# A change to a kernel

A Trainium2 kernel in raw Bass. Each change is traced through the code before it is run; then its result is given, and at the end why.

## The inputs

From the reference program:

~~~python
D_MODEL = 1024
BATCH = 1
SEQ = 512
DEPTH = 2
F32 = jnp.float32
N_BRANCH = 4
ROPE_THETA = 500000.0
NORM_EPS = 1e-6
Q_BLOCK = 128
NEG_INF = -1e30
GDN_HEADS = 4
GDN_DK = 64
GDN_DV = 64
GDN_CONV = 4
GDN_CHUNK = 64
MLA_HEADS = 4
MLA_Q_LORA = 256
MLA_KV_LORA = 128
MLA_NOPE = 64
MLA_ROPE = 32
MLA_DV = 64
RWKV_HEADS = 4
RWKV_DH = 64
RWKV_DECAY_LORA = 64
RWKV_AAA_LORA = 64
RWKV_GATE_LORA = 128
RWKV_GN_EPS = 64e-5
DSA_HEADS = 4
DSA_DH = 64
IDX_HEADS = 8
IDX_DH = 64
IDX_TOPK_MAX = 256
D_FF = 4 * D_MODEL
GDN_QKV = 2 * GDN_HEADS * GDN_DK + GDN_HEADS * GDN_DV
GDN_SPLITS = (GDN_QKV, GDN_HEADS, GDN_HEADS, GDN_HEADS * GDN_DV)
MLA_SPLITS = (MLA_Q_LORA, MLA_KV_LORA, MLA_ROPE)
RWKV_W = RWKV_HEADS * RWKV_DH
RWKV_SPLITS = (RWKV_W, RWKV_W, RWKV_W, RWKV_DECAY_LORA, RWKV_AAA_LORA, RWKV_GATE_LORA)
DSA_W = DSA_HEADS * DSA_DH
DSA_SPLITS = (IDX_HEADS * IDX_DH, IDX_DH, IDX_HEADS, DSA_W, DSA_W, DSA_W)
GATE_SPLITS = (D_MODEL,) * N_BRANCH
~~~

The reference program's inputs, by name, type and shape:

~~~text
x: float32 [1, 512, 1024]
positions: int32 [1, 512]
mix_norm_g: float32 [2, 1024]
w_in: float32 [2, 1024, 7920]
gdn_conv_w: float32 [2, 4, 768]
gdn_a_log: float32 [2, 4]
gdn_dt_bias: float32 [2, 4]
gdn_norm_g: float32 [2, 64]
mla_q_norm_g: float32 [2, 256]
mla_kv_norm_g: float32 [2, 128]
mla_w_uq: float32 [2, 256, 384]
mla_w_ukv: float32 [2, 128, 512]
rwkv_mu: float32 [2, 1024]
rwkv_w0: float32 [2, 256]
rwkv_w_w2: float32 [2, 64, 256]
rwkv_a0: float32 [2, 256]
rwkv_w_a2: float32 [2, 64, 256]
rwkv_w_g2: float32 [2, 128, 256]
rwkv_k_k: float32 [2, 256]
rwkv_k_a: float32 [2, 256]
rwkv_r_k: float32 [2, 4, 64]
rwkv_ln_w: float32 [2, 256]
rwkv_ln_b: float32 [2, 256]
w_out_gdn: float32 [2, 256, 1024]
w_out_mla: float32 [2, 256, 1024]
w_out_rwkv: float32 [2, 256, 1024]
w_out_dsa: float32 [2, 256, 1024]
w_o: float32 [2, 1024, 1024]
mlp_norm_g: float32 [2, 1024]
w_up: float32 [2, 1024, 4096]
w_down: float32 [2, 4096, 1024]
final_norm_g: float32 [1024]
~~~

## The kernel

This version passes the check below. Parts that the changes do not touch are left out, as marked.

~~~python
from contextlib import ExitStack
import numpy as np
import concourse.bass as bass
from concourse import mybir
ALU = mybir.AluOpType
ACT = mybir.ActivationFunctionType
F32 = mybir.dt.float32
F32R = mybir.dt.float32r
I32 = mybir.dt.int32
AX_X = mybir.AxisListType.X
P = 128
T = 512
D = 1024
L = 2
KT = D // P
TT = T // P
C = 64
NC = T // C
H = 4
# ... lines 20 to 37 left out
QUARTERS = 4
def unit_list():
    u = [("rw", i) for i in range(8)] + [("misc", i) for i in range(2)]
    u += [("gd", i) for i in range(6)] + [("merge", 2, 0)]
# ... lines 42 to 52 stand in the diff
            u += [("up", 8 * q + i) for i in range(8)]
        if q >= 1:
            u += [("down", q - 1, i) for i in range(8)]
    return u
UNITS = unit_list()
NU = len(UNITS)
GATE_STEPS = tuple(range(1, 13))
# ... lines 60 to 109 left out
    at, cols = 0, []
# ... lines 111 to 126 left out
def build(nc, x_in, pos_in, wstream, par_in, const_in, tabs, x_dram, out):
    ctx = ExitStack()
    with ctx:
# ... lines 130 to 133 left out
        h_hi = sb("h_hi", [P, KT, T], F32R)
        h_lo = sb("h_lo", [P, KT, T], F32R)
# ... lines 136 to 148 left out
        ab = sb("ab", [P, TT, 16])
# ... lines 150 to 154 left out
        with nc.sbuf_tensor("arena", [P, AQ * T], F32) as arena:
            pass
        parts = sb("parts", [P, 4, KT, T], F32R)
        def ar(q, shape, at=0):
            n = int(np.prod(shape))
            v = arena[:, q * T + at:q * T + at + n]
            if len(shape) == 1:
                return v
            names = " ".join("abcd"[:len(shape)])
            return v.rearrange(f"p ({names}) -> p {names}", **{k: s for k, s in zip("abcd", shape)})
        xT = ar(AQ - KT, (KT, T))
        def cst(name):
            a, w = CONST[name]
            return consts[:, a:a + w]
# ... lines 169 to 174 left out
        S, per, before, key = {}, {}, {}, {}
# ... lines 176 to 185 left out
        a_full = sem("a_full")
# ... lines 187 to 199 left out
        tab_m_here = sem("tab_m_here")
        out_done = sem("out_done")
        dve_step = sem("dve_step")
# ... lines 203 to 228 left out
        def at(l, name, k):
            return l * per[key[name]] + before[name] + k
# ... lines 231 to 236 left out
            def next(self, pool, done, value=None):
                i = self.used[pool] % len(self.pools[pool])
                self.used[pool] += 1
                sem_, emptied = self.reader[pool][i]
                if value is None:
                    self.counts[key[done]] = self.counts.get(key[done], 0) + 1
                    value = self.counts[key[done]]
                self.reader[pool][i] = (S[done], value)
                return self.pools[pool][i], sem_, emptied
# ... lines 246 to 248 left out
            def next(self):
                self.n += 1
                return self.n
            def bank(self):
                return self.banks[(self.n - 1) % len(self.banks)]
        def of_parity(view, hp):
            return view.rearrange("p (k x) c -> p k x c", x=2)[:, :, hp, :]
        def quarter(i):
            return slice(i * C, (i + 1) * C)
# ... lines 258 to 270 left out
        G = dict(
            g_of=gsm[:, 4, :].unsqueeze(2).to_broadcast([P, M, C]),
            ci=mg[:, 0:6, :], zi=mg[:, 4:6, :], co=ar(31, (6, T)), z=ar(13, (2, T)), sig=ar(37, (6, T)), sq=ar(0, (4, T)), rs=ar(37, (4, T)),
            egc=ar(15, (2, T)), ers=ar(17, (2, T)), beta=ar(19, (2, T)), kb=ar(0, (2, T)), rt=ar(2, (2, T)), et=ar(4, (2, T)),
            bh=ar(21, (2, T)), vb=ar(23, (2, T)), d=ar(7, (M, C)), u=ar(37, (M, C)), arb=ar(39, (M, C)),
            e_tok=ar(15, (TT, 256)), v_tok=ar(19, (TT, 256)), b_tok=ar(17, (TT, 256)),
            x=ar(25, (M, C)), y=ar(27, (M, C)), t=ar(29, (M, C)),
            wt=ar(0, (2, T)), up=ar(4, (TT, 256)), o=ar(7, (2, T)), sq2=ar(9, (2, T)),
            g_wide=ar(41, (M * C,)), b_wide=ar(43, (M * C,)),
# ... lines 280 to 293 stand in the diff
        mg_hi, mg_lo = parts[:, 0], parts[:, 1]
        up_hi = [parts[:, 0], parts[:, 2]]
        up_lo = [parts[:, 1], parts[:, 3]]
        relu = ar(32, (2, T))
        relu2 = ar(34, (2, T))
        squares = [ar(8, (2, T)), ar(16, (2, T))]
# ... lines 300 to 302 left out
        POS = dict(i=ar(20, (T,)).bitcast(I32), f=ar(21, (T,)), ang=ar(22, (T,)), k=ar(23, (T,)), sin=ar(24, (2, T)), cos=ar(26, (2, T)),
# ... lines 304 to 306 left out
        def _(sp):
            sp.dma_start(consts[:, 0:2 * P], const_in[:, 0:2 * P]).then_inc(const_here, 16)
            for half in range(2):
                cols = slice(half * D // 2, (half + 1) * D // 2)
                sp.dma_start(xin[:, :, cols], x_in.rearrange("(t p) d -> p t d", p=P)[:, :, cols]).then_inc(x_here[half], 16)
            sp.dma_start(consts[:, 2 * P:], const_in[:, 2 * P:]).then_inc(more_here, 16)
            sp.dma_start(POS["i"], pos_in.partition_broadcast(P)).then_inc(pos_here, 16)
            for g in range(L * NU):
                l, u = divmod(g, NU)
                if g >= RING:
                    sp.wait_ge(S["split_lo"], g - RING + 1)
                sp.dma_start(ring[:, g % RING, :, :], wstream[g, :, 0:KT * P].rearrange("p (k n) -> p k n", n=P)).then_inc(w_here[g % RING], 16)
                if UNITS[u][0] == "merge":
                    n = merges_to(g)
                    if n >= OUT_RING:
                        sp.wait_ge(S["mg_done"], n - OUT_RING + 1)
                    sp.dma_start(out_ring[:, n % OUT_RING, :, :], wstream[g, :, KT * P:].rearrange("p (k n) -> p k n", n=P)).then_inc(out_here[n % OUT_RING], 16)
                if UNITS[u] == ("rw", 4):
                    if l == 0:
                        sp.wait_ge(S["x_t"], 8)
# ... lines 327 to 334 stand in the diff
                cols = slice(half * D // 2, (half + 1) * D // 2)
                sp.wait_ge(S["o_tok"], TT * (half + 1))
                sp.dma_start(out.rearrange("(t p) d -> p t d", p=P)[:, :, cols], xout[:, :, cols]).then_inc(out_done, 16)
            sp.wait_ge(out_done, 32)
        @block.gpsimd
        def _(pool):
            pool.dma_start(par[:], par_in[0]).then_inc(par_here, 16)
            for g in range(L * NU):
                l, u = divmod(g, NU)
                pool.wait_ge(S["split_hi"], g + 1)
                for half in range(2):
                    ks = slice(4 * half, 4 * half + 4)
                    raw = ring[:, g % RING, ks, :]
                    ins = nc.gpsimd.tensor_tensor(w_lo[:, g % SPLIT, ks, :], raw, w_hi[:, g % SPLIT, ks, :].bitcast(F32), ALU.subtract)
                ins.then_inc(S["split_lo"], 1)
                if g == 3:
                    for i in range(2):
                        pool.wait_ge(S["tab"], i + 1)
                        pool.dma_start(tabs[i, 0], POS["cos"][:, i, :]).then_inc(tab_out, 16)
                        pool.dma_start(tabs[i, 1], POS["sin"][:, i, :]).then_inc(tab_out, 16)
                if UNITS[u] == ("ds", 0):
# ... lines 356 to 363 stand in the diff
                    pool.dma_start(par[:], par_in[l + 1]).then_inc(par_here, 16)
        @block.tensor
        def _(pe):
# ... lines 367 to 386 left out
            def feat_group(want, l, hi, lo, pool, done, sem_name=None, k0=0):
                g = begin_unit(want, l)
                b, reader, emptied = banks.next(pool, done)
                pe.wait_ge(reader, emptied)
                split_product(g, b, hi, lo, sem_name, k0).then_inc(a_full if pool == "a" else v_full, 1)
            def mean_square(l):
# ... lines 393 to 395 left out
                mm(b[:], cst("ones"), sums[1], start=True, stop=True).then_inc(v_full, 1)
# ... lines 397 to 409 left out
            def gate(l, br, m):
                g = begin_unit(("merge", br, m), l)
                b, reader, emptied = banks.next("a", "mg_sig")
                pe.wait_ge(reader, emptied)
                split_product(g, b, h_hi, h_lo).then_inc(a_full, 1)
                return merges_to(g)
            def gates(l, br, i):
                return [gate(l, br, 2 * i), gate(l, br, 2 * i + 1)]
            def merge(l, br, slot, i, output=None):
                numbers = gates(l, br, i)
                if output:
                    pe.wait_ge(S[output], at(l, output, per[output]))
                merge_outputs(slot, numbers)
            def merge_outputs(slot, numbers):
                for j in range(2):
                    b, reader, emptied = banks.next("v", "mg_done")
                    pe.wait_ge(reader, emptied)
                    n = numbers[j]
                    pe.wait_ge(out_here[n % OUT_RING], 16 * (n // OUT_RING + 1))
                    for k in range(2):
                        ins = mm(b[:], out_ring[:, n % OUT_RING, k, :], yo[:, slot, k, :], start=k == 0, stop=k == 1)
                    ins.then_inc(v_full, 1)
# ... lines 432 to 449 left out
            def gate_pieces(l, br, i, numbers):
                for j in range(2):
                    g = begin_unit(("merge", br, 2 * i + j), l)
                    numbers.append(merges_to(g))
                    b, reader, emptied = banks.next("f", "mg_raw")
                    banks.counts["mg_sig"] += 1
                    pe.wait_ge(reader, emptied)
                    for k in range(KT):
                        mm(b[:], w_hi[:, g % SPLIT, k, :], h_hi[:, k, :], start=k == 0, stop=False)
                        mm(b[:], w_hi[:, g % SPLIT, k, :], h_lo[:, k, :], start=False, stop=False)
                        if k % 2 == 1:
                            yield
                    pe.wait_ge(S["split_lo"], g + 1)
                    for k in range(KT):
                        ins = mm(b[:], w_lo[:, g % SPLIT, k, :], h_hi[:, k, :], start=False, stop=k == KT - 1)
                        if k == 3:
                            yield
                    ins.then_inc(f_full, 1)
                    yield
# ... lines 469 to 479 left out
            def pair_matrices(lhs, rhs, x):
                b0, reader, emptied = banks.next("v", x + "_mat")
                pe.wait_ge(reader, emptied)
                b1, reader, emptied = banks.next("v", x + "_mat")
# ... lines 484 to 520 left out
            def through(l, x, V, rhs):
                pe.wait_ge(S[x + "_x"], at(l, x + "_x", 2 * len(LEVELS)))
                b0, reader, emptied = banks.next("a", x + "_wt")
                pe.wait_ge(reader, emptied)
                b1, reader, emptied = banks.next("a", x + "_wt")
# ... lines 526 to 577 left out
            def attention(l, x, q_of, k_of, fill):
                V = Dv if x == "d" else Mv
                steps = [(qt, h) for qt in range(TT) for h in range(H)]
                for i in range(len(steps) + 3):
                    if i < len(steps) and i % 2 == 0:
                        qt, h = steps[i]
                        n = (qt + 1) * P
                        b0, reader, emptied = banks.next("v", x + "_ss")
                        pe.wait_ge(reader, emptied)
                        b1, reader, emptied = banks.next("v", x + "_ss")
# ... lines 588 to 597 left out
                            ins = nc.tensor.transpose(b[:, k * P:(k + 1) * P], V["ss"][:, j % 4, k * P:(k + 1) * P], cst("ident"))
# ... lines 599 to 612 left out
            def output_transposes(l, x, qt):
                V = Dv if x == "d" else Mv
                pe.wait_ge(S[x + "_o"], at(l, x + "_o", 4 * qt + 4))
                b, reader, emptied = banks.next("a", x + "_y")
                pe.wait_ge(reader, emptied)
                for f in range(2):
                    ins = nc.tensor.transpose(b[:, f * P:(f + 1) * P], V["y"][:, qt % 2, f * P:(f + 1) * P], cst("ident"))
                ins.then_inc(a_full, 1)
# ... lines 621 to 628 left out
            for l in range(L):
# ... lines 630 to 670 left out
                numbers = [gate(l, 2, 0)]
# ... lines 672 to 679 left out
                pieces = unit_pieces(l, [("gd", 6), ("gd", 7)], "g_z")
# ... lines 681 to 684 left out
                more = [gate(l, 2, 2)]
# ... lines 686 to 702 left out
                mm(b[:, 0:M], cst("upto"), gsm[:, 4, :], start=True, stop=True).then_inc(v_full, 1)
# ... lines 704 to 706 left out
                numbers = [gate(l, 2, 6)]
# ... lines 708 to 711 left out
                numbers.append(gate(l, 2, 7))
                merge_outputs(0, numbers)
                invert(l, "g", G, lambda n: None)
                pe.wait_ge(S["g_tok"], at(l, "g_tok", 6))
# ... lines 716 to 734 stand in the diff
                    if i == 3:
                        for nm in ("dup", "dup_rot"):
                            b, reader, emptied = banks.next("v", "d_ik")
                            pe.wait_ge(reader, emptied)
                            mm(b[:], cst(nm), misc[:, 1, :], start=True, stop=True).then_inc(v_full, 1)
                    for j in () if i == 2 else (0, 1) if i == 3 else (i - 2,):
                        src = Dv["iq"][:, j, :] if j < 4 else Dv["q"][:, j - 4, :] if j < 6 else Dv["k"][:, j - 6, :]
                        b, reader, emptied = banks.next("v", "d_rot")
# ... lines 743 to 748 stand in the diff
                    pe.wait_ge(reader, emptied)
                    for t2 in range(2):
                        for f in range(2):
# ... lines 752 to 776 stand in the diff
                for k in range(2):
                    ins = mm(b[:], cst("ones"), Mv["sq"][:, k, :], start=k == 0, stop=k == 1)
                ins.then_inc(a_full, 1)
# ... lines 780 to 786 stand in the diff
                    pe.wait_ge(reader, emptied)
                    for k in range(2):
                        ins = mm(b[0:96, :], pr("uq")[:, k * 384 + h * 96:k * 384 + (h + 1) * 96], Mv["cq"][:, k, :], start=k == 0, stop=k == 1)
                    ins.then_inc(a_full, 1)
                for h in range(H):
# ... lines 792 to 804 left out
                mm(b[0:96, :], cst("rot_m")[64:96, 0:96], misc[64:96, 1, :], start=True, stop=True).then_inc(v_full, 1)
                for h in range(H):
                    b, reader, emptied = banks.next("v", "m_rot")
# ... lines 808 to 814 stand in the diff
                pe.wait_ge(S["m_v"], at(l, "m_v", 2))
                numbers = []
                pieces = gate_pieces(l, 1, 0, numbers)
                attention(l, "m", lambda h, qt: Mv["q"][0:96, h, qt * P:(qt + 1) * P],
                          lambda h, n: Mv["k"][0:96, h, 0:n], lambda i: next(pieces) if i in GATE_STEPS else None)
                more = [gate(l, 1, 2)]
# ... lines 821 to 830 stand in the diff
                    else:
                        feat_group(("wo", i), l, mg_hi, mg_lo, "v", "wo_done")
                for q in range(QUARTERS + 1):
# ... lines 834 to 858 left out
        def _(act):
# ... lines 860 to 901 left out
            def merge_sig(l, count=2):
                for _ in range(count):
                    act.wait_ge(a_full, filled.next())
                    b = filled.bank()
                    n = sigs[0]
                    if n >= GATES:
                        act.wait_ge(S["mg_done"], n - GATES + 1)
                    act_fn(sg[:, n % GATES, :], b[:], ACT.Sigmoid).then_inc(S["mg_sig"], 1)
                    sigs[0] += 1
                    split_next()
            def piecewise_sig(l, i):
                if i in (GATE_STEPS[5], GATE_STEPS[11]):
                    act.wait_ge(f_full, filled_f.next())
                    n = sigs[0] + (i == GATE_STEPS[11])
                    if n >= GATES:
                        act.wait_ge(S["mg_done"], n - GATES + 1)
                    act_fn(sg[:, n % GATES, :], filled_f.bank()[:], ACT.Copy).then_inc(S["mg_raw"], 1)
                    split_next()
            def late_sig(l, n):
                act.wait_ge(S["mg_raw"], at(l, "mg_raw", n))
                for _ in range(2):
                    n = sigs[0]
                    act_fn(sg[:, n % GATES, :], sg[:, n % GATES, :], ACT.Sigmoid).then_inc(S["mg_sig"], 1)
                    sigs[0] += 1
            units = [0]
            def split_next():
                g = units[0]
                if g < L * NU:
                    act.wait_ge(w_here[g % RING], 16 * (g // RING + 1))
                    act_fn(w_hi[:, g % SPLIT, :, :], ring[:, g % RING, :, :],
                           ACT.Copy).then_inc(S["split_hi"], 1)
                    units[0] += 1
# ... lines 934 to 944 left out
            def attention(l, x, V, slot, fill):
                steps = [(qt, h) for qt in range(TT) for h in range(H)]
                for i in range(len(steps) + 3):
                    if i < len(steps):
                        qt, h = steps[i]
                        n = (qt + 1) * P
                        act.wait_ge(S[x + "_ss"], at(l, x + "_ss", i + 1))
                        act_fn(V["ss"][:, i % 4, 0:n], V["ss"][:, i % 4, 0:n], ACT.Exp, scale=-1.0, bias=att[:, 0, i % 4:i % 4 + 1],
                               accum_out=att[:, 1, i % 4:i % 4 + 1]).then_inc(S[x + "_p"], 1)
                    if 2 <= i < len(steps) + 2:
                        j = i - 2
                        qt, h = steps[j]
                        act.wait_ge(a_full, filled.next())
                        b = filled.bank()
                        if j >= 3:
                            act.wait_ge(S[x + "_o"], at(l, x + "_o", j - 2))
                        act_fn(V["pt"][:, j % 3, 0:qt + 1, :], b[:, 0:(qt + 1) * P].rearrange("p (k n) -> p k n", n=P), ACT.Copy).then_inc(S[x + "_pt"], 1)
                    if i in OUTPUT_STEPS:
                        take_output(x, slot, OUTPUT_STEPS.index(i))
                    fill(i)
            def take_output(x, slot, qt):
                act.wait_ge(a_full, filled.next())
                b = filled.bank()
                act_fn(yo[:, slot, :, qt * P:(qt + 1) * P], b[:, 0:2 * P].rearrange("p (f n) -> p f n", n=P), ACT.Copy).then_inc(S[x + "_y"], 1)
# ... lines 969 to 981 left out
            for l in range(L):
# ... lines 983 to 1055 left out
                def conv_sigmoid(c):
                    if c in (3, 7):
                        act.wait_ge(f_full, filled_f.next())
                        act.wait_ge(S["g_conv"], at(l, "g_conv", 6))
                        act_fn(G["zi"][:, c // 4, :], filled_f.bank()[:], ACT.Copy).then_inc(S["g_z"], 1)
# ... lines 1061 to 1072 left out
                for i in range(6):
# ... lines 1074 to 1076 left out
                    dst = (G["egc"], G["ers"], G["beta"])[i // 2][:, f, :]
                    act_fn(dst, b[:], ACT.Exp if i < 4 else ACT.Copy).then_inc(S["g_feat"], 1)
# ... lines 1079 to 1086 left out
                merge_sig(l, 1)
                invert(l, "g", G, lambda n: None)
                after_inverse(l, "g", G)
                def take_first(c):
                    if c in (3, 7):
                        act.wait_ge(f_full, filled_f.next())
# ... lines 1093 to 1148 stand in the diff
                    act_fn(Mv["k"][0:64, h, :], b[0:64, :], ACT.Copy).then_inc(S["m_k"], 1)
                for half in range(2):
                    act.wait_ge(a_full, filled.next())
# ... lines 1152 to 1161 stand in the diff
                    if i > 1:
                        merge_sig(l)
                    for m in range(mg_tile, mg_tile + 2):
                        act.wait_ge(S["mg_done"], at(l, "mg_done", 24 + m + 1))
                        act_fn(mg_hi[:, m, :], mg[:, m, :], ACT.Copy).then_inc(S["mg_hi"], 1)
                    mg_tile += 2
                act.wait_ge(x_back, 16 * (l + 1))
                for m in range(8):
                    act.wait_ge(S["wo_done"], at(l, "wo_done", m + 1))
                    act_fn(h_hi[:, m, :], xT[:, m, :], ACT.Copy, scale=pr("mlp_g", m)).then_inc(S["n_hi"], 1)
                    split_next()
                    square(l, 1, m)
                for q in range(QUARTERS + 1):
                    if q < QUARTERS:
                        for i in range(8):
# ... lines 1177 to 1181 left out
                            act_fn(relu[:, n % 2, :], b[:], ACT.Relu).then_inc(S["up_relu"], 1)
# ... lines 1183 to 1192 left out
            for half in range(2):
                for t in range(TT):
                    act.wait_ge(a_full, filled.next())
                    b = filled.bank()
                    act_fn(xout[:, t, half * T:(half + 1) * T], b[:], ACT.Copy).then_inc(S["o_tok"], 1)
        @block.vector
        def _(dve):
# ... lines 1200 to 1202 left out
            def reached(name):
                name = key.get(name, name)
                counts[name] = counts.get(name, 0) + 1
                return counts[name]
            def link(ins):
                ins.then_inc(dve_step, 1)
                dve.wait_ge(dve_step, reached("step"))
            def tt(out_, a, b, op):
                link(v.tensor_tensor(out_, a, b, op))
# ... lines 1212 to 1215 left out
            MUL, ADD, SUB = ALU.mult, ALU.add, ALU.subtract
# ... lines 1217 to 1222 left out
            def norm(l, gain, parts=True):
# ... lines 1224 to 1231 left out
                for k in range(KT + 1):
                    if k < KT:
                        ins = v.scalar_tensor_tensor(mg[:, k, :], xT[:, k, :], pr(gain, k), b[:], MUL, MUL)
# ... lines 1235 to 1280 left out
            def scan(l, x, V, fill):
# ... lines 1282 to 1284 left out
                for c in range(NC):
# ... lines 1286 to 1293 left out
                    for h in range(H):
                        f, hp = divmod(h, 2)
                        hr = slice(hp * C, (hp + 1) * C)
                        ins = v.scalar_tensor_tensor(out=s_z[hr, f, hp, :], in0=s_z[hr, f, hp, :], scalar=pc[hr, f, c:c + 1],
# ... lines 1298 to 1302 left out
            def merge(l, first=False):
                for _ in range(2):
                    n = merged[0]
                    m = n % 8
                    dve.wait_ge(v_full, filled.next())
                    b = filled.bank()
                    dve.wait_ge(S["mg_sig"], n + 1)
                    s = sg[:, n % GATES, :]
                    if first:
                        v.tensor_tensor(mg[:, m, :], b[:], s, MUL).then_inc(S["mg_done"], 1)
                        dve.wait_ge(S["mg_done"], reached("mg_done"))
                    else:
                        tt(s, b[:], s, MUL)
                        v.tensor_tensor(mg[:, m, :], mg[:, m, :], s, ADD).then_inc(S["mg_done"], 1)
                        dve.wait_ge(S["mg_done"], reached("mg_done"))
                    merged[0] += 1
            def attention(l, x, V, scale, bias):
                steps = [(qt, h) for qt in range(TT) for h in range(H)]
                scores = {}
# ... lines 1322 to 1332 left out
                        v.tensor_tensor_reduce(V["ss"][:, i % 4, 0:n], b[:, 0:n], bias(qt), -scale, 3e38, ADD, ALU.min,
                                               att[:, 0, i % 4:i % 4 + 1]).then_inc(S[x + "_ss"], 1)
# ... lines 1335 to 1359 left out
            for l in range(L):
                dve.wait_ge(par_here, 16 * (l + 1))
                norm(l, "mix_g")
                if l == 0:
# ... lines 1364 to 1376 left out
                    for i in range(2):
                        dve.wait_ge(S["tab_sin"], i + 1)
                        cos = POS["cos"][:, i, :]
                        tt(cos, cos, cos, MUL)
                        v.tensor_scalar(cos, cos, -2.0, 1.0, MUL, ADD).then_inc(S["tab"], 1)
# ... lines 1382 to 1398 left out
                v.tensor_tensor(R["tmp"], R["kk"], R["kk"], MUL).then_inc(S["r_sq"], 1)
# ... lines 1400 to 1419 left out
                    v.scalar_tensor_tensor(R["tmp"][:, f, :], k_[:, f, :], pr("r_k", f), r_[:, f, :], MUL, MUL).then_inc(S["r_bsq"], 1)
# ... lines 1421 to 1478 left out
                v.tensor_tensor(R["sq"], R["o"], R["o"], MUL).then_inc(S["r_sq2"], 1)
# ... lines 1480 to 1483 left out
                v.tensor_tensor(G["sq"], G["co"][:, 0:4, :], G["co"][:, 0:4, :], MUL).then_inc(S["g_sq"], 1)
# ... lines 1485 to 1513 left out
                v.tensor_tensor(G["co"][:, 2:4, :], G["co"][:, 2:4, :], G["rs"][:, 2:4, :], MUL).then_inc(S["g_qk"], 1)
# ... lines 1515 to 1540 left out
                cos, sin = Dv["tab"][:, 0, :], Dv["tab"][:, 1, :]
                dve.wait_ge(v_full, filled.next())
                b = filled.bank()
                v.tensor_tensor(Dv["ik"], b[:], cos, MUL).then_inc(S["d_ik"], 1)
                dve.wait_ge(S["d_ik"], reached("d_ik"))
                dve.wait_ge(v_full, filled.next())
                b = filled.bank()
# ... lines 1548 to 1586 stand in the diff
                    tt(Dv["tmp"], b[:], sin, MUL)
# ... lines 1588 to 1617 stand in the diff
                dve.wait_ge(S["m_krb"], reached("m_krb"))
                tt(Mv["kr"][rp, :], misc[rp, 1, :], cos, MUL)
                for h in range(H):
                    v.tensor_tensor(Mv["k"][rp, h, :], Mv["kr"][rp, :], Mv["tmp"][rp, :], ADD).then_inc(S["m_kr"], 1)
                    dve.wait_ge(S["m_kr"], reached("m_kr"))
                for h in range(H):
                    dve.wait_ge(v_full, filled.next())
                    b = filled.bank()
                    tt(Mv["tmp"][rp, :], b[rp, :], sin, MUL)
                    x_ = Mv["q"][rp, h, :]
                    tt(x_, x_, cos, MUL)
                    v.tensor_tensor(x_, x_, Mv["tmp"][rp, :], ADD).then_inc(S["m_rot"], 1)
# ... lines 1630 to 1635 stand in the diff
                    if i >= 1:
                        for m in range(2 * i - 2, 2 * i):
                            dve.wait_ge(S["mg_hi"], at(l, "mg_hi", m + 1))
                            v.tensor_tensor(mg_lo[:, m, :], mg[:, m, :], mg_hi[:, m, :].bitcast(F32), SUB).then_inc(S["mg_lo"], 1)
                dve.wait_ge(x_back, 16 * (l + 1))
                for m in range(KT):
                    dve.wait_ge(v_full, filled.next())
                    b = filled.bank()
                    v.tensor_tensor(xT[:, m, :], xT[:, m, :], b[:], ADD).then_inc(S["wo_done"], 1)
# ... lines 1645 to 1651 left out
                for q in range(QUARTERS + 1):
# ... lines 1653 to 1661 left out
                    if q >= 1:
                        for m in range(KT):
# ... lines 1664 to 1666 left out
                            v.tensor_tensor(xT[:, m, :], xT[:, m, :], scaled, ADD).then_inc(S["down_done"], 1)
# ... lines 1668 to 1672 left out
def stream_layout(w):
# ... lines 1674 to 1677 left out
    for l in range(L):
        wi = w["w_in"][l]
        for u, unit in enumerate(UNITS):
            dst = out[l * NU + u].reshape(P, 10, P)
# ... lines 1682 to 1714 left out
        at, n = PAR[name]
# ... lines 1716 to 1754 left out
~~~

## The check

Each version is built for the chip and then run in the instruction-level simulator with its race detector on. The run must end, and the outputs must be finite and agree with the reference within bounds. A version can fail by a data race, a semaphore race, a deadlock, NaN or inf, wrong values, a read of memory that it has not written, or a refusal by the build. The simulator fills memory that was never written with NaN and refuses most reads of bytes that still belong to an earlier tile. The race detector takes semaphore waits and drains, with what follows from them, as order. Queue order serves between TensorE's matmuls and transposes, except in the row-tile case below; on another engine it does not order a compute instruction's write after an earlier compute instruction's read, whatever the distance. It also counts as data races, when nothing orders them, two engines on one PSUM bank and 32-partition quadrant, reads included; two matmuls from different row tiles of one tiling mode into one bank and quadrant; and two Pool instructions in which different Q7 cores both read or both write the same 16 partitions, the cores being counted from each operand's start partition. A wait on an engine's compute instruction covers its earlier compute instructions. Most reads of SBUF or PSUM bytes last written under another tensor's name are refused, padding included.

## Change 1, to the kernel above

~~~diff
--- before.py
+++ after.py
@@ -42,11 +42,11 @@
     u += [("gd", i) for i in range(6, 8)]
     u += [("merge", 2, i) for i in range(1, 8)]
     u += [("ds", i) for i in range(10)]
-    u += [("merge", 0, i) for i in range(4)]
+    u += [("merge", 0, i) for i in range(2)]
     u += [("cq", i) for i in range(2)]
-    u += [("merge", 0, i) for i in range(4, 8)]
+    u += [("merge", 0, i) for i in range(2, 8)]
+    u += [("merge", 1, i) for i in range(8)]
     u += [("merge", 3, i) for i in range(8)]
-    u += [("merge", 1, i) for i in range(8)]
     u += [("wo", i) for i in range(8)]
     for q in range(QUARTERS + 1):
         if q < QUARTERS:
@@ -280,14 +280,14 @@
         )
         conv_out = lambda c: mg[:, (c + 6) % 8, :]
         Dv = dict(
-            rl=ar(0, (2, T)), sc=ar(2, (T,)), wk=ar(3, (T,)), gt=ar(4, (T,)), eq=ar(5, (T,)), cum=ar(6, (T,)), bias=ar(7, (TT, T)),
-            ss=ar(11, (4, T)), iq=ar(15, (4, T)), q=ar(19, (2, T)), k=ar(21, (2, T)), vf=ar(23, (2, T)), pt=ar(39, (3, TT, P)), y=ar(36, (2, 256)),
-            v=ar(25, (TT, 256)), tab=ar(27, (2, T)), ik=ar(29, (T,)), tmp=ar(35, (T,)),
+            rl=ar(11, (4, T)), scores=ar(2, (3, T)), wk=ar(5, (T,)), gt=ar(6, (T,)), eq=ar(30, (T,)), cum=ar(31, (T,)), bias=ar(7, (TT, T)),
+            iq=ar(15, (4, T)), q=ar(19, (2, T)), k=ar(21, (2, T)), vf=ar(23, (2, T)), v=ar(25, (TT, 256)), tab=ar(27, (2, T)), ik=ar(29, (T,)),
+            tmp=ar(35, (T,)), ss=ar(11, (4, T)), pt=ar(15, (3, TT, P)), y=ar(24, (2, 256)),
         )
         Mv = dict(
-            cq=ar(37, (2, T)), sq=ar(2, (3, T)), rs=ar(5, (2, T)), q=ar(7, (4, T)), k=ar(11, (4, T)), v=ar(15, (TT, 256)),
-            tab=ar(17, (2, T)), tmp=ar(19, (T,)), bias=ar(20, (T,)), kr=ar(21, (T,)),
-            ss=ar(22, (4, T)), pt=ar(26, (3, TT, P)), y=ar(29, (2, 256)),
+            cq=ar(37, (2, T)), sq=ar(15, (3, T)), rs=ar(23, (2, T)), q=ar(39, (4, T)), k=ar(11, (4, T)), v=ar(43, (TT, 256)),
+            tab=ar(27, (2, T)), tmp=ar(29, (T,)), bias=ar(32, (T,)), kr=ar(33, (T,)),
+            ss=ar(15, (4, T)), pt=ar(34, (3, TT, P)), y=ar(23, (2, 256)),
         )
         xin = ar(0, (TT, D))
         xout = ar(0, (TT, D))
@@ -327,8 +327,8 @@
                     else:
                         sp.wait_ge(S["down_done"], at(l - 1, "down_done", 8 * QUARTERS))
                     sp.dma_start(x_dram, xT).then_inc(x_away, 16)
-                if UNITS[u] == ("merge", 1, 0):
-                    sp.wait_ge(S["m_q"], at(l, "m_q", H))
+                if UNITS[u] == ("merge", 3, 0):
+                    sp.wait_ge(S["m_o"], at(l, "m_o", 16))
                     sp.wait_ge(x_away, 16 * (l + 1))
                     sp.dma_start(xT, x_dram).then_inc(x_back, 16)
             for half in range(2):
@@ -356,8 +356,8 @@
                     pool.wait_ge(tab_out, 64)
                     pool.wait_ge(S["g_u"], at(l, "g_u", 2))
                     pool.dma_start(Dv["tab"], tabs[0].rearrange("k p t -> p k t")).then_inc(tab_d_here, 16)
-                if UNITS[u] == ("merge", 3, 2):
-                    pool.wait_ge(S["d_o"], at(l, "d_o", 16))
+                if UNITS[u] == ("merge", 0, 3):
+                    pool.wait_ge(S["d_rot"], at(l, "d_rot", 8))
                     pool.dma_start(Mv["tab"], tabs[1].rearrange("k p t -> p k t")).then_inc(tab_m_here, 16)
                 if UNITS[u] == ("up", 2) and l + 1 < L:
                     pool.wait_ge(S["n_h"], at(l, "n_h", 16))
@@ -716,19 +716,17 @@
                 through(l, "g", G, G["v_tok"])
                 pieces = unit_pieces(l, [("ds", 0), ("ds", 1)], "d_in")
                 scan(l, "g", G, lambda c: next(pieces))
-                def index_scores(qt):
+                index_steps = iter([(qt, f) for qt in range(1, TT) for f in range(4)])
+                def index_pair():
+                    qt, f = next(index_steps)
                     n = (qt + 1) * P
-                    for f in range(4):
-                        b0, reader, emptied = banks.next("a", "d_sc")
-                        pe.wait_ge(reader, emptied)
-                        b1, reader, emptied = banks.next("a", "d_sc")
-                        pe.wait_ge(reader, emptied)
-                        mm(b0[:, 0:n], Dv["iq"][0:C, f, qt * P:n], Dv["ik"][0:C, 0:n], start=True, stop=True).then_inc(a_full, 1)
-                        mm(b1[:, 0:n], Dv["iq"][C:P, f, qt * P:n], Dv["ik"][C:P, 0:n], start=True, stop=True).then_inc(a_full, 1)
+                    b0, reader, emptied = banks.next("a", "d_sc")
+                    pe.wait_ge(reader, emptied)
+                    b1, reader, emptied = banks.next("a", "d_sc")
+                    pe.wait_ge(reader, emptied)
+                    mm(b0[:, 0:n], Dv["iq"][0:C, f, qt * P:n], Dv["ik"][0:C, 0:n], start=True, stop=True).then_inc(a_full, 1)
+                    mm(b1[:, 0:n], Dv["iq"][C:P, f, qt * P:n], Dv["ik"][C:P, 0:n], start=True, stop=True).then_inc(a_full, 1)
                 for i in range(2, 10):
-                    if i == 7:
-                        pe.wait_ge(S["d_rot"], at(l, "d_rot", 4))
-                        index_scores(1)
                     if i == 3:
                         block_sums(l, "g_sq2", 1, G["sq2"], 2, "g_gv", "a")
                     feat_group(("ds", i), l, h_hi, h_lo, "a", "d_in" if i < 8 else "d_vf")
@@ -743,6 +741,10 @@
                         pe.wait_ge(reader, emptied)
                         pe.wait_ge(S["d_in"], at(l, "d_in", j + 1))
                         mm(b[:], cst("rot_d"), src, start=True, stop=True).then_inc(v_full, 1)
+                    if i >= 6:
+                        if i == 6:
+                            pe.wait_ge(S["d_rot"], at(l, "d_rot", 4))
+                        index_pair()
                 pe.wait_ge(S["d_vf"], at(l, "d_vf", 2))
                 for half in range(2):
                     b, reader, emptied = banks.next("a", "d_v")
@@ -752,25 +754,17 @@
                             t = 2 * half + t2
                             ins = nc.tensor.transpose(b[:, t2 * 256 + f * P:t2 * 256 + (f + 1) * P], Dv["vf"][:, f, t * P:(t + 1) * P], cst("ident"))
                     ins.then_inc(a_full, 1)
-                for qt in range(1, TT):
-                    if qt > 1:
-                        index_scores(qt)
-                    merge(l, 0, 1, qt - 1)
-                    if qt == 2:
-                        for i in range(2):
-                            feat_group(("cq", i), l, h_hi, h_lo, "a", "m_in")
-                merge(l, 0, 1, 3)
-                numbers = []
-                pieces = gate_pieces(l, 3, 0, numbers)
-                pe.wait_ge(S["d_rot"], at(l, "d_rot", 8))
-                attention(l, "d", lambda h, qt: Dv["q"][quarter(h % 2), h // 2, qt * P:(qt + 1) * P],
-                          lambda h, n: Dv["k"][quarter(h % 2), h // 2, 0:n], lambda i: next(pieces) if i in GATE_STEPS else None)
-                more = [gate(l, 3, 2)]
-                output_transposes(l, "d", 3)
-                more.append(gate(l, 3, 3))
-                pe.wait_ge(S["d_y"], at(l, "d_y", 4))
-                merge_outputs(0, numbers)
-                merge_outputs(0, more)
+                def indexed_merge(i):
+                    numbers = []
+                    for j in range(2):
+                        numbers.append(gate(l, 0, 2 * i + j))
+                        index_pair()
+                    merge_outputs(1, numbers)
+                indexed_merge(0)
+                for i in range(2):
+                    feat_group(("cq", i), l, h_hi, h_lo, "a", "m_in")
+                    index_pair()
+                indexed_merge(1)
                 pe.wait_ge(S["m_sq"], at(l, "m_sq", 1))
                 b, reader, emptied = banks.next("a", "m_nv")
                 pe.wait_ge(reader, emptied)
@@ -780,7 +774,7 @@
                 b, reader, emptied = banks.next("a", "m_nv")
                 pe.wait_ge(reader, emptied)
                 mm(b[:], cst("ones"), Mv["sq"][:, 2, :], start=True, stop=True).then_inc(a_full, 1)
-                merge(l, 3, 0, 2)
+                indexed_merge(2)
                 pe.wait_ge(S["m_c"], at(l, "m_c", 1))
                 for h in range(H):
                     b, reader, emptied = banks.next("a", "m_q")
@@ -808,7 +802,7 @@
                     pe.wait_ge(reader, emptied)
                     pe.wait_ge(S["m_q"], at(l, "m_q", h + 1))
                     mm(b[0:96, :], cst("rot_m")[0:96, 0:96], Mv["q"][0:96, h, :], start=True, stop=True).then_inc(v_full, 1)
-                merge(l, 3, 0, 3)
+                merge(l, 0, 1, 3)
                 pe.wait_ge(S["m_rot"], at(l, "m_rot", 4))
                 pe.wait_ge(S["m_kr"], at(l, "m_kr", 4))
                 pe.wait_ge(S["m_k"], at(l, "m_k", 4))
@@ -821,10 +815,24 @@
                 output_transposes(l, "m", 3)
                 more.append(gate(l, 1, 3))
                 pe.wait_ge(S["m_y"], at(l, "m_y", 4))
+                merge_outputs(0, numbers)
+                merge_outputs(0, more)
+                for i in range(2, 4):
+                    merge(l, 1, 0, i)
+                pe.wait_ge(S["d_rot"], at(l, "d_rot", 8))
+                pe.wait_ge(S["d_v"], at(l, "d_v", 2))
+                numbers = []
+                pieces = gate_pieces(l, 3, 0, numbers)
+                attention(l, "d", lambda h, qt: Dv["q"][quarter(h % 2), h // 2, qt * P:(qt + 1) * P],
+                          lambda h, n: Dv["k"][quarter(h % 2), h // 2, 0:n], lambda i: next(pieces) if i in GATE_STEPS else None)
+                more = [gate(l, 3, 2)]
+                output_transposes(l, "d", 3)
+                more.append(gate(l, 3, 3))
+                pe.wait_ge(S["d_y"], at(l, "d_y", 4))
                 merge_outputs(1, numbers)
                 merge_outputs(1, more)
                 for i in range(2, 4):
-                    merge(l, 1, 1, i)
+                    merge(l, 3, 1, i)
                 for i in range(8):
                     if i == 0:
                         feat_group(("wo", i), l, mg_hi, mg_lo, "v", "wo_done", "mg_lo", at(l, "mg_lo", 0))
@@ -1093,56 +1101,52 @@
                         act_fn(Dv["iq"][:, c // 4, :], filled_f.bank()[:], ACT.Copy).then_inc(S["d_in"], 1)
                         split_next()
                 outputs(l, "g", G, take_first)
-                def rectify(qt):
-                    n = (qt + 1) * P
-                    for h in range(8):
-                        i = 8 * (qt - 1) + h
+                index_steps = iter(range(12))
+                def rectify_pair():
+                    pair = next(index_steps)
+                    n = (pair // 4 + 2) * P
+                    for i in range(2 * pair, 2 * pair + 2):
                         act.wait_ge(a_full, filled.next())
                         b = filled.bank()
-                        if i >= 2:
-                            act.wait_ge(S["d_acc"], at(l, "d_acc", i - 1))
-                        act_fn(Dv["rl"][:, i % 2, 0:n], b[:, 0:n], ACT.Relu).then_inc(S["d_sc"], 1)
-                for i in range(2, 8):
-                    if i == 7:
-                        rectify(1)
+                        if i >= 4:
+                            act.wait_ge(S["d_acc"], at(l, "d_acc", i - 3))
+                        act_fn(Dv["rl"][:, i % 4, 0:n], b[:, 0:n], ACT.Relu).then_inc(S["d_sc"], 1)
+                for i in range(2, 10):
                     if i == 3:
                         inverse_roots(G["sq2"], (1.0 / C, 1.0 / C), "eps", "g_gv", "g_gs")
                     act.wait_ge(a_full, filled.next())
                     b = filled.bank()
-                    dst = Dv["iq"][:, i, :] if i < 4 else Dv["q"][:, i - 4, :] if i < 6 else Dv["k"][:, i - 6, :]
-                    act_fn(dst, b[:], ACT.Copy).then_inc(S["d_in"], 1)
+                    if i < 8:
+                        dst = Dv["iq"][:, i, :] if i < 4 else Dv["q"][:, i - 4, :] if i < 6 else Dv["k"][:, i - 6, :]
+                        act_fn(dst, b[:], ACT.Copy).then_inc(S["d_in"], 1)
+                    else:
+                        act_fn(Dv["vf"][:, i - 8, :], b[:], ACT.Copy).then_inc(S["d_vf"], 1)
                     split_next()
-                for f in range(2):
-                    act.wait_ge(a_full, filled.next())
-                    b = filled.bank()
-                    act_fn(Dv["vf"][:, f, :], b[:], ACT.Copy).then_inc(S["d_vf"], 1)
-                    split_next()
+                    if i >= 6:
+                        rectify_pair()
                 for half in range(2):
                     act.wait_ge(a_full, filled.next())
                     b = filled.bank()
                     act_fn(Dv["v"][:, 2 * half:2 * half + 2, :], b[:].rearrange("p (t n) -> p t n", n=256), ACT.Copy).then_inc(S["d_v"], 1)
-                for qt in range(1, TT):
-                    if qt > 1:
-                        rectify(qt)
-                    merge_sig(l)
-                    if qt == 2:
-                        for j in range(2):
-                            act.wait_ge(a_full, filled.next())
-                            b = filled.bank()
-                            act_fn(Mv["cq"][:, j, :], b[:], ACT.Copy).then_inc(S["m_in"], 1)
-                            split_next()
-                merge_sig(l)
-                attention(l, "d", Dv, 0, lambda i: piecewise_sig(l, i))
-                late_sig(l, 2)
-                merge_sig(l, 1)
-                take_output("d", 0, 3)
-                merge_sig(l, 1)
+                def indexed_sig():
+                    for j in range(2):
+                        merge_sig(l, 1)
+                        rectify_pair()
+                indexed_sig()
+                for j in range(2):
+                    act.wait_ge(a_full, filled.next())
+                    b = filled.bank()
+                    act_fn(Mv["cq"][:, j, :], b[:], ACT.Copy).then_inc(S["m_in"], 1)
+                    split_next()
+                    rectify_pair()
+                indexed_sig()
                 inverse_roots(Mv["rs"], (1.0 / 256, 1.0 / 128), "eps", "m_nv", "m_rs")
-                merge_sig(l)
+                indexed_sig()
                 for h in range(H):
                     act.wait_ge(a_full, filled.next())
                     b = filled.bank()
                     act_fn(Mv["q"][0:96, h, :], b[0:96, :], ACT.Copy).then_inc(S["m_q"], 1)
+                act.wait_ge(S["d_acc"], at(l, "d_acc", 24))
                 for h in range(H):
                     act.wait_ge(a_full, filled.next())
                     b = filled.bank()
@@ -1152,10 +1156,17 @@
                     b = filled.bank()
                     act_fn(Mv["v"][:, 2 * half:2 * half + 2, :], b[:].rearrange("p (t n) -> p t n", n=256), ACT.Copy).then_inc(S["m_v"], 1)
                 merge_sig(l)
-                attention(l, "m", Mv, 1, lambda i: piecewise_sig(l, i))
+                attention(l, "m", Mv, 0, lambda i: piecewise_sig(l, i))
+                late_sig(l, 2)
+                merge_sig(l, 1)
+                take_output("m", 0, 3)
+                merge_sig(l, 1)
+                merge_sig(l)
+                merge_sig(l)
+                attention(l, "d", Dv, 1, lambda i: piecewise_sig(l, i))
                 late_sig(l, 4)
                 merge_sig(l, 1)
-                take_output("m", 1, 3)
+                take_output("d", 1, 3)
                 merge_sig(l, 1)
                 mg_tile = 0
                 for i in range(4):
@@ -1548,39 +1559,52 @@
                 v.tensor_tensor(Dv["tmp"], b[:], sin, MUL).then_inc(S["d_ik"], 1)
                 dve.wait_ge(S["d_ik"], reached("d_ik"))
                 tt(Dv["ik"], Dv["ik"], Dv["tmp"], ADD)
-                def select(qt):
-                    i = 8 * (qt - 1)
+                index_steps = iter(range(12))
+                def score_pair():
+                    pair = next(index_steps)
+                    qt, f = pair // 4 + 1, pair % 4
                     n = (qt + 1) * P
-                    sc, wk, gt, eq, cum = (Dv[x_][:, 0:n] for x_ in ("sc", "wk", "gt", "eq", "cum"))
-                    for h in range(8):
+                    sc = Dv["scores"][:, qt - 1, 0:n]
+                    for h in (2 * f, 2 * f + 1):
+                        i = 8 * (qt - 1) + h
                         dve.wait_ge(S["d_sc"], at(l, "d_sc", i + 1))
-                        iw, rl = ab[:, qt, 8 + h:9 + h], Dv["rl"][:, i % 2, 0:n]
+                        iw, rl = ab[:, qt, 8 + h:9 + h], Dv["rl"][:, i % 4, 0:n]
                         if h == 0:
                             v.tensor_scalar(sc, rl, iw, None, MUL).then_inc(S["d_acc"], 1)
                             dve.wait_ge(S["d_acc"], reached("d_acc"))
                         else:
                             v.scalar_tensor_tensor(sc, rl, iw, sc, MUL, ADD).then_inc(S["d_acc"], 1)
                             dve.wait_ge(S["d_acc"], reached("d_acc"))
-                        i += 1
-                    tt(sc[:, qt * P:n], sc[:, qt * P:n], cst("causal"), ADD)
+                    if f == 3:
+                        tt(sc[:, qt * P:n], sc[:, qt * P:n], cst("causal"), ADD)
+                def select(qt):
+                    n = (qt + 1) * P
+                    sc = Dv["scores"][:, qt - 1, 0:n]
+                    wk, gt, eq, cum = (Dv[x_][:, 0:n] for x_ in ("wk", "gt", "eq", "cum"))
                     src = sc
                     for r in range(TOPK // 8):
                         link(v.max(m8[:], src))
                         if r < TOPK // 8 - 1:
                             link(v.match_replace(wk, m8[:], src, -3e38))
                             src = wk
+                        yield
                     ts(gt, sc, m8[:, 7:8], None, ALU.is_gt)
                     link(v.tensor_reduce(sml[:, 6:7], gt, AX_X, ADD))
                     ts(sml[:, 7:8], sml[:, 6:7], -1.0, float(TOPK), MUL, ADD)
+                    yield
                     ts(eq, sc, m8[:, 7:8], None, ALU.is_equal)
                     link(v.tensor_tensor_scan(cum, eq, eq, 0.0, ADD, ALU.max))
                     stt(eq, cum, sml[:, 7:8], eq, ALU.is_le, MUL)
+                    yield
                     tt(gt, gt, eq, ADD)
                     v.tensor_scalar(Dv["bias"][:, qt, 0:n], gt, -NEG, NEG, MUL, ADD).then_inc(S["d_bias"], 1)
                     dve.wait_ge(S["d_bias"], reached("d_bias"))
+                    yield
+                selection = (qt for qt in range(1, TT) for _ in select(qt))
+                def go_on(steps):
+                    for _ in range(steps):
+                        next(selection)
                 for i in range(8):
-                    if i == 4:
-                        select(1)
                     x_ = Dv["iq"][:, i, :] if i < 4 else Dv["q"][:, i - 4, :] if i < 6 else Dv["k"][:, i - 6, :]
                     dve.wait_ge(v_full, filled.next())
                     b = filled.bank()
@@ -1588,30 +1612,43 @@
                     tt(x_, x_, cos, MUL)
                     v.tensor_tensor(x_, x_, Dv["tmp"], ADD).then_inc(S["d_rot"], 1)
                     dve.wait_ge(S["d_rot"], reached("d_rot"))
-                for qt in range(1, TT):
-                    if qt > 1:
-                        select(qt)
-                    merge(l)
+                    if i >= 4:
+                        score_pair()
+                go_on(3)
+                score_pair()
+                go_on(4)
+                score_pair()
                 merge(l)
-                attention(l, "d", Dv, C ** -0.5, lambda qt: Dv["bias"][:, qt, 0:(qt + 1) * P] if qt else cst("causal"))
-                dve.wait_ge(tab_m_here, 16 * (l + 1))
-                rp = slice(64, 96)
-                cos, sin = Mv["tab"][rp, 0, :], Mv["tab"][rp, 1, :]
-                link(v.memset(Mv["bias"], 0.0))
-                v.tensor_copy(Mv["bias"][:, 3 * P:T], cst("causal")).then_inc(S["m_bias"], 1)
-                dve.wait_ge(S["m_bias"], reached("m_bias"))
+                go_on(2)
+                score_pair()
+                go_on(4)
+                score_pair()
                 dve.wait_ge(S["m_in"], at(l, "m_in", 2))
                 tt(Mv["sq"][:, 0:2, :], Mv["cq"], Mv["cq"], MUL)
                 v.tensor_tensor(Mv["sq"][:, 2, :], misc[:, 0, :], misc[:, 0, :], MUL).then_inc(S["m_sq"], 1)
                 dve.wait_ge(S["m_sq"], reached("m_sq"))
+                go_on(2)
+                score_pair()
+                go_on(3)
+                score_pair()
                 merge(l)
-                merge(l)
+                go_on(2)
                 dve.wait_ge(S["m_rs"], at(l, "m_rs", 1))
                 for f in range(2):
                     stt(Mv["cq"][:, f, :], Mv["cq"][:, f, :], pr("q_g", f), Mv["rs"][:, 0, :], MUL, MUL)
                 v.scalar_tensor_tensor(misc[:, 0, :], misc[:, 0, :], pr("kv_g", 0), Mv["rs"][:, 1, :], MUL, MUL).then_inc(S["m_c"], 1)
                 dve.wait_ge(S["m_c"], reached("m_c"))
+                score_pair()
+                go_on(2)
+                score_pair()
                 merge(l)
+                link(v.memset(Mv["bias"], 0.0))
+                v.tensor_copy(Mv["bias"][:, 3 * P:T], cst("causal")).then_inc(S["m_bias"], 1)
+                dve.wait_ge(S["m_bias"], reached("m_bias"))
+                go_on(4)
+                dve.wait_ge(tab_m_here, 16 * (l + 1))
+                rp = slice(64, 96)
+                cos, sin = Mv["tab"][rp, 0, :], Mv["tab"][rp, 1, :]
                 dve.wait_ge(v_full, filled.next())
                 b = filled.bank()
                 v.tensor_tensor(Mv["tmp"][rp, :], b[rp, :], sin, MUL).then_inc(S["m_krb"], 1)
@@ -1630,6 +1667,15 @@
                     dve.wait_ge(S["m_rot"], reached("m_rot"))
                 merge(l)
                 attention(l, "m", Mv, 96 ** -0.5, lambda qt: Mv["bias"][:, (3 - qt) * P:T])
+                go_on(9)
+                merge(l)
+                merge(l)
+                go_on(9)
+                merge(l)
+                for _ in selection:
+                    pass
+                merge(l)
+                attention(l, "d", Dv, C ** -0.5, lambda qt: Dv["bias"][:, qt, 0:(qt + 1) * P] if qt else cst("causal"))
                 for i in range(5):
                     if i < 4:
                         merge(l)
~~~

### Trace

1. Hunks in order.
- `unit_list`: `cq` moves after two `("merge", 0, i)` units, and branch 1 now precedes branch 3.
- `Dv`/`Mv`: new arena quarters. `rl` 11-14, `scores` 2-4, `wk` 5, `gt` 6, `eq` 30, `cum` 31, `iq` 15-18, `pt` 15-17, `y` 24. `Mv` has `sq` 15-17, `rs` 23-24, `q` 39-42, `k` 11-14, `v` 43-44, `tab` 27-28, `tmp` 29, `bias` 32, `kr` 33, `ss` 15-18, `pt` 34-36, `y` 23.
- SP: the `xT` reload is tied to `("merge", 3, 0)` and `m_o` 16.
- Pool: the `Mv["tab"]` load is tied to `("merge", 0, 3)` and `d_rot` 8.
- PE: `index_scores` becomes `index_pair`, spread over ds, merge and cq units. The attentions swap order, with output slots m 0 and d 1.
- ACT: `rectify_pair` with four `rl` slots, reordered to match, plus a wait on `d_acc` 24.
- DVE: `score_pair`, `select` as a generator driven by `go_on`, and attention m before d.

2. Do the three engines agree on twelve pairs? PE issues pairs 0-3 at ds 6-9, 4-5 in `indexed_merge(0)`, 6-7 after the cq groups, 8-9 in `indexed_merge(1)`, and 10-11 in `indexed_merge(2)`. ACT calls `rectify_pair` in the same places. DVE scores 0-3 at `i >= 4`, then 4, 5, a merge, 6, 7, `m_sq`, 8, 9, a merge, `m_c`, 10, 11. All total twelve, so counts agree.

3. Can the `rl` ring stall? `Dv["rl"][:, i % 4, 0:n]` waits for `d_acc` i-3 from i=4. Pair 2 needs accumulation 2, from pair 0. DVE scores pair 0 after rotation 4, which PE issued before that pair. Pair 7 (i=14,15) needs up to 12, which is pair 5, scored before the first DVE merge. No cycle appears. For pair 10 (i=20,21), ACT needs 17 and 18, the pair 8 results; DVE gives these after `m_sq`, before the merge that needs later gates. This also progresses.

4. Does `select` run ahead of its scores? One call yields TOPK//8 + 3 times. The TOPK definition is left out; bias for tile 0 is plain causal, which means at least 128 keys are kept. With 128 there are 19 steps. The steps taken before pair 7 number 3+4+2+4=13, all in qt=1. Step 20, before pair 10, is the last of the group 19-20 and starts qt=2, whose pairs 4-7 are done. qt=3 begins at step 39, after all twelve. The generator state is safe, and a larger TOPK only delays the next tile.

5. Does anything needed by paused selection get overwritten in attention m? Selection holds 2-10, 30 and 31. Attention m uses 11-18, 23, 27-29, 32-36 and 39-44. These are disjoint. `Dv["q"]`, `Dv["k"]` and `Dv["v"]`, at 19-22 and 25-26, also survive.

6. Is `Mv["k"]` at 11-14 safe against `rl`? ACT waits for `d_acc` 24 before its first `m_k` write, so DVE's last read of `rl` is done. For `Mv["tab"]` over `Dv["tab"]`, Pool waits for `d_rot` 8, behind every cos/sin read. `Mv["tmp"]` over `ik` at 29 is written only after all twelve scorings, each of which waited for ACT, which waited for PE's read. Those three are ordered.

7. Is `Mv["sq"]` at 15-17 safe against `iq` at 15-18? The reads are `mm(b0[:, 0:n], Dv["iq"][0:C, f, qt * P:n], ...)` and its C:P twin. Pair 8 is (3, 0): columns 384-511 of quarter 15. Pair 9 is (3, 1), quarter 16. Pair 10 is (3, 2), quarter 17. Pair 11 is (3, 3), quarter 18.
The writes are DVE's `tt(Mv["sq"][:, 0:2, :], Mv["cq"], Mv["cq"], MUL)`, covering all of 15 and 16, and `v.tensor_tensor(Mv["sq"][:, 2, :], misc[:, 0, :], ...)`, covering 17. Both stand after the `score_pair` for pair 7, and before pair 8 is scored.

8. What could put PE's pair 8 before DVE's write? DVE has waited for `d_sc` through 16 (pair 7), for gates 0 and 1 through `merge`, and for `m_in` 2. ACT signals `m_in` 2 before `rectify_pair` for pair 7. None of those depends on PE's pair 8, issued later after gate 2. PE read to DVE write therefore has no edge.

9. What could put the write before the read? PE's wait on `m_sq` follows the whole of `indexed_merge(1)`. Before pair 8, PE waits only for the gate's split weights and for "a" bank readers, which are ACT increments (`mg_sig`, `d_sc`, `m_in`). ACT's `d_sc` waits reach back to `d_acc`. Pair 7 needed `d_acc` 12, which is before the `sq` write, and DVE's pair 8 accumulation (17) comes after it but is itself waiting for PE's pair 8. Thus no signal following the write can reach PE first. For pair 9, ACT waits for `d_acc` 15 and 16 in rectifying pair 9, also no later than pair 7. So PE's reads of quarters 15 and 16 and DVE's writes to them are unordered.

10. What of pair 10? PE has then waited for `m_sq`, so its read of quarter 17 is ordered after the write. It reads squares of the KV input in place of `iq` for f=2. That corrupts the index scores of the last query tile, and the top-k mask with them, on every schedule. Step 7's overlap is a race for pairs 8 and 9, and a plain clobber for pair 10.

11. Remaining places. `Mv["rs"]` at 23-24 over `vf`: ACT has already waited for the value transposes' `a_full`, closed. `xT` (the last eight quarters; the value of AQ is left out) reloads after `m_o` 16, past the readers of `Mv["q"]`, `cq` and `v` in attention m. The SP stall sits after the weight of merge 3,0, seven units beyond merge 1,1, so weights for attention m are delivered. In attention d, `ss` 11-14 and `pt` 15-17 replace `Mv["k"]` and `Mv["ss"]` after all merges of branch 1. `yo` slots 0 and 1 match between `take_output` and `merge_outputs`.

12. Weighing. The pair 8 and 9 overlap is unordered by semaphores on any schedule, and the detector works on such order rather than timing. The pair 10 clobber gives finite wrong scores, but values are compared only at the end. No deadlock or illegal operand was found. The forecast is a data race in SBUF between DVE's `Mv["sq"]` writes and PE's `Dv["iq"]` reads, with wrong values behind it.

Verdict before the run: it fails with a data race (chance of passing: 4 in 100).

### Result

The version failed with a data race.

~~~text
RaceCondition: Single-core race (core 0)
WRITE(arena) without proper synchronization with prior op READ(arena) which is PE instruction #2816, but this WRITE is only synchronized with PE instructions through #2791.
Prior Instruction I-4868 :  PE Matmult wait:S[d_sc]>=16 out=[dt.float32@bank_a0_set:[[512, 128], [1, 512]]] in=[dt.float32@arena_set+14848:[[23040, 64], [1, 512]], dt.float32@arena_set+8064:[[23040, 64], [1, 128]]] start_tensor_calc=True stop_tensor_calc=True tile_size=(64, 128) tile_position=(0, 0)  update:S[a_full]++1
Current Instruction I-17651 : DVE TensorTensor wait:S[m_in]>=2 out=[dt.float32@arena_set+7680:[[23040, 128], [1, 1024]]] in=[dt.float32@arena_set+18944:[[23040, 128], [1, 1024]], dt.float32@arena_set+18944:[[23040, 128], [1, 1024]]] op=AluOpType.mult  update:S[dve_step]++1
~~~

## Trying a fix

Step 9 found this for pair 8: PE #2816 reads offset 8064, columns 384-511 of quarter 15, while the DVE write at 7680 starts there and is ordered only through #2791. Moving `sq` to 39-41, idle until `m_q`, also cures pairs 9 and 10.

~~~diff
--- before.py
+++ after.py
@@ -286,5 +286,5 @@
         )
         Mv = dict(
-            cq=ar(37, (2, T)), sq=ar(15, (3, T)), rs=ar(23, (2, T)), q=ar(39, (4, T)), k=ar(11, (4, T)), v=ar(43, (TT, 256)),
+            cq=ar(37, (2, T)), sq=ar(39, (3, T)), rs=ar(23, (2, T)), q=ar(39, (4, T)), k=ar(11, (4, T)), v=ar(43, (TT, 256)),
             tab=ar(27, (2, T)), tmp=ar(29, (T,)), bias=ar(32, (T,)), kr=ar(33, (T,)),
             ss=ar(15, (4, T)), pt=ar(34, (3, TT, P)), y=ar(23, (2, 256)),
~~~

Quarters 39-41 lie clear of `iq`, `cq` and the selection. The old `arb` and `g_wide` accesses precede `m_in` 2. ACT overwrites the squares with `Mv["q"]` only after a later `a_full`, which PE's queue places behind its reads of `sq`. The arena total is unchanged. The remaining risk is a second fault hidden by this race, in the reordered waits or in left-out lines; none shows in the printed code. Chance of passing: 84 in 100.

The patched version passed the check.

The run confirms that the patched version builds and passes; it was not run on a chip. The patch cures the fault by placement alone: it adds no wait and gives up neither an overlap nor a part of the change. The forecast's "accesses precede `m_in` 2" rests partly on left-out lines, which the pass supports but does not print. The printed code shows no further place to mend.

## Why change 1 failed

The deciding rule comes from the check: a write by another engine needs order after an earlier read, and queue order on the reader's side does not reach DVE. The Trainium skill's overview likewise says that the engines meet only through semaphores. In the passing kernel `sq=ar(2, (3, T))` lay clear of `iq` and was written after attention d, past every index read.

A chip would be harmed too: pair 10 reads quarter 17 after PE's `m_sq` wait, so it gets squares (not run).

The trace in hindsight. Steps 7 to 9 decided it, and the message names their pair. Step 9's "only" is too narrow: `merge_outputs` in `indexed_merge(0)` also waits, before pair 8, for "v" bank readers, which are DVE increments, and for `out_here`. Those DVE increments come no later than DVE's first `merge` of branch 0, before the `sq` write, so the step's finding stands.

Step 4 assumed a left-out `TOPK` of 128, and step 11 left AQ open; the row of 23040 gives 45, so `xT` is 37-44. Step 10's clobber of quarter 17 is gone in the patched version, where `sq` no longer touches `iq`; the stopped run never showed pair 10's values. The pass also bears out, for the simulator, the `rl` ring, the paused selection and the other overlays.

To carry over. When work once done before a phase is spread through it, recompute the lifetime of each operand up to its last read. Compare that with every buffer newly laid over it, and look for order, made by semaphore waits or drains and what follows from them, from that last read to the first write.
